# A change to a kernel

A Trainium2 kernel in raw Bass. Each change is traced through the code before it is run; then its result is given, and at the end why.

## The inputs

From the reference program:

~~~python
D_MODEL = 1024
BATCH = 1
SEQ = 512
DEPTH = 2
HGRN_HEADS = 4
HGRN_DK = D_MODEL // (2 * HGRN_HEADS)
HGRN_DV = D_MODEL // (2 * HGRN_HEADS)
RET_HEADS = 4
RET_DK = D_MODEL // (2 * RET_HEADS)
RET_DV = D_MODEL // (2 * RET_HEADS)
LIN_CHUNK = 64
EVEN_COLS = [HGRN_HEADS * HGRN_DK, HGRN_HEADS * HGRN_DK, HGRN_HEADS * HGRN_DV, HGRN_HEADS * HGRN_DV,
             RET_HEADS * RET_DK, RET_HEADS * RET_DK, RET_HEADS * RET_DV, RET_HEADS * RET_DV]
EVEN_MIX_OUT = HGRN_HEADS * HGRN_DV + RET_HEADS * RET_DV
NSA_HD = 64
NSA_HEADS = D_MODEL // NSA_HD
NSA_KV_GROUPS = 2
CMP_BLOCK = 32
CMP_STRIDE = 16
SLC_BLOCK = 64
SLC_TOPN = 16
WINDOW = 512
Q_BLOCK = 128
KVW = NSA_KV_GROUPS * NSA_HD
ODD_COLS = [NSA_HEADS * NSA_HD, KVW, KVW, KVW, KVW, KVW, KVW, 3 * NSA_HEADS]
FFN_HIDDEN = ((8 * D_MODEL // 3 + 255) // 256) * 256
N_EVEN = (DEPTH + 1) // 2
N_ODD = DEPTH // 2
RMS_EPS = 1e-6
NEG_INF = -1e30
FORCE_SCORE = 1e9
GRID_W = 64
CTX_LEN = 256
HEAD_DIM = 64
def setup_inputs(seed=0):
    out = dict(first_inputs(seed))
    for name, value in second_inputs(seed + 1).items():
        if name != "x":
            out[name + "_2"] = value
    return out
def setup_inputs(seed=0):
    import zlib
    import numpy as np
    out = dict(_drawn_inputs(seed))
    spreads = {}
    factors = {'ffn_norm': 2.9,
     'final_norm': 2.957,
     'hgrn_lower_bounds': 8.0,
     'hgrn_out_norm': 5.912,
     'ret_out_norm': 5.916,
     'cmp_pos_k': 64.0,
     'ctx_2': 4.413,
     'ada_b_2': 2.771,
     'diff_lambda_2': 8.0,
     'diff_subln_g_2': 64.0,
     'q_norm_g_2': 39.863,
     'k_norm_g_2': 34.915,
     'conv_b_2': 23.494,
     'cmp_pos_v': 7.491,
     'cmp_w1_k': 4.456,
     'cmp_w2_k': 4.784}
    for name, (base, spread) in spreads.items():
        noise = np.random.default_rng([zlib.crc32(name.encode()), seed]).standard_normal(out[name].shape)
        drawn = base * np.exp(spread * noise) if base else spread * noise
        out[name] = __import__('jax').numpy.asarray(drawn.astype(out[name].dtype))
    for name, factor in factors.items():
        out[name] = (out[name] * factor).astype(out[name].dtype)
    return out
~~~

## The kernel

This version passes the check below. Parts that the changes do not touch are left out, as marked.

~~~python
from contextlib import ExitStack
import numpy as np
import concourse.bass as bass
from concourse import mybir
F32 = mybir.dt.float32
F32R = mybir.dt.float32r
U32 = mybir.dt.uint32
ACT = mybir.ActivationFunctionType
ALU = mybir.AluOpType
AX = mybir.AxisListType
P = 128
T = 512
# ... lines 13 to 15 left out
CTX = 256
NK = CTX + T
# ... lines 18 to 20 left out
CMP_BLOCK, CMP_STRIDE = 32, 16
NC = T // CMP_STRIDE - CMP_BLOCK // CMP_STRIDE + 1
# ... lines 23 to 57 left out
def with_ada(name, first=0):
    if name not in ADA_JOB0:
        return False
    return 0 <= first - ADA_FIRST.get(name, 0) < ADA_PAIRS[name]
def ada_skipped(name):
    return PAIR0[name] + ADA_FIRST.get(name, 0) - ADA_JOB0[name]
def ada_who(name):
    return (1, 0) if ADA_JOB0[name] < ADA_CTX else (0, ADA_CTX)
VEC, _c = {}, 0
for _name, _n in [("mix0", 8), ("mix1", 8), ("ffn0", 8), ("ffn1", 8), ("final", 8), ("lb", 8), ("hgrn_g", 1),
                  ("ret_g", 1), ("ada_b", 96), ("subln", 1), ("qn", 1), ("kn", 1),
                  ("conv_w", 24), ("conv_b", 8), ("ln_g", 32), ("ln_b", 32), ("lam", 4)]:
    VEC[_name] = _c
    _c += _n
NVEC = _c
TAB, _c = {}, 0
for _name, _n in [("ident", P), ("ones", P), ("half_ones", P), ("eps", 1)]:
    TAB[_name] = _c
    _c += _n
NTAB = _c
LEVELS = (1, 2, 4, 8, 16, 32, 64)
HGRN_TAB = P * (1 + len(LEVELS))
RET_TAB = HEADS_L * T
NCP = 32
SLOPES = [2.0 ** (-8.0 * (h + 1) / NSA_HEADS) for h in range(NSA_HEADS)]
def counts_before(step):
    at, before = 0, {}
    for name, _ in PLAN:
        before[name] = at
        at += step(name)
    return before
HIDDEN_BEFORE = counts_before(lambda n: 8 if n[:3] == "mlp" and "up" in n or n == "conv_in"
                              else PAIRS[n] if "up" in n else 0)
G_BEFORE = counts_before(lambda n: 8 if n in ("mix_in", "nsa_in", "attn_in", "conv_in") else 0)
MIX_UNITS = 32
MIX_F, MIX_Q, MIX_V, MIX_GATE, MIX_RV, MIX_RQK, MIX_RG = 0, 4, 8, 12, 16, 20, 28
GRAM_AFTER = {8: 0, 10: 1, 11: 2, 13: 3, 15: 4, 17: 5, 19: 6, 21: 7, 22: 8, 24: 9}
TURN_AFTER = {9: 0, 10: 1, 11: 2, 12: 3, 17: 4, 18: 5, 19: 6, 20: 7}
def mix_bank(u):
    return u if u < 2 else u + 4 if u < 4 else u % 2
NSA_JOBS = 8 * TT * 2
ATT_JOBS = 32
ATT_UNITS = [("aq", m) for m in range(4)] + [("bq", m) for m in range(4)] + [("bk", 0), ("bv", 0)]
ATT_UNITS += [("ak", m) for m in range(4)] + [("av", m) for m in range(4)]
ATT_CTX = 8
ROPE_TILES = ATT_UNITS[0:4] + ATT_UNITS[10:11] + ATT_UNITS[4:8] + ATT_UNITS[11:14] + ATT_UNITS[8:9]
NORM_TILES = ATT_UNITS[4:9]
ROPE_AT = {4: (0,), 5: (1,), 6: (2,), 7: (3,), 11: (4,), 12: (5, 6), 13: (7, 8), 14: (9, 10), 15: (11, 12)}
SWAP_HALVES = [*range(16, 32), *range(16)]
V_BANK = (6, 4, 6, 6, 6)
TURNS = [[j] if j < 16 else [16 + 2 * (j - 16), 17 + 2 * (j - 16)] for j in range(ATT_JOBS)]
N_TURNS = 48
def out_tile(t):
    return t // 4 if t < 16 else 4 + (t - 16) // 8
O_READY_AT = {(4 * (u + 1) if u < 4 else 17 + 8 * (u - 3)): (u, (4 * (u + 1) if u < 4 else 16 + 8 * (u - 3)) - 1)
              for u in range(7)}
def row(ap):
    return ap.rearrange("p (a n) -> p a n", a=1)
def program(nc, dram, out):
    with ExitStack() as ctx:
        def sem(name):
            return ctx.enter_context(nc.semaphore(name))
        cursor = [nc.sbuf_base]
        cursor[0] = (cursor[0] + 63) // 64 * 64
        def size_of(shape):
            n = 4
            for k in shape[1:]:
                n *= k
            return (n + 63) // 64 * 64
        def sb(name, shape, dt=F32):
            t = nc.alloc_sbuf_tensor_at(name, shape, dt, offset=cursor[0])
            cursor[0] += size_of(shape)
            return t
        def overlay(prefix, items, start=0):
            at, made = ARENA + start, {}
            for name, shape in items:
                made[name] = nc.alloc_sbuf_tensor_at(prefix + name, shape, F32, offset=at)
                at += size_of(shape)
            assert at <= LIMIT, (prefix, at - LIMIT)
            return made
        LIMIT = nc.sbuf_usable_end() if callable(nc.sbuf_usable_end) else nc.sbuf_usable_end
        x = sb("x", [P, KT, T])
        H_AT = cursor[0]
        h_hi, h_lo = sb("h_hi", [P, KT, T], F32R), sb("h_lo", [P, KT, T], F32R)
        G_HI_AT = cursor[0]
        g_hi = sb("g_hi", [P, KT, T], F32R)
        G_LO_AT = cursor[0]
        g_lo = sb("g_lo", [P, KT, T], F32R)
        w_raw = [sb(f"w_raw{s}", [P, KT, P]) for s in range(2)]
        w_hi = [sb(f"w_hi{s}", [P, KT, P], F32R) for s in range(2)]
        w_lo = [sb(f"w_lo{s}", [P, KT, P], F32R) for s in range(2)]
        ada_raw = sb("ada_raw", [P, D])
        ada_col = sb("ada_col", [P, 1])
        tab = sb("tab", [P, NTAB])
        vec = sb("vec", [P, NVEC])
        mod = sb("mod", [P, 96, 2])
        sb_aux = sb("aux", [P, 64])
        ln_cols = sb("ln_cols", [P, 64])
        ARENA = cursor[0]
        banks = ctx.enter_context(nc.psum_tensor("banks", [P, 8, T], F32))
        psum = [banks[:, b, :] for b in range(8)]
        def table(name, rows=P, cols=P):
            return tab[0:rows, TAB[name]:TAB[name] + cols]
        ident, ones, half_ones = (table(n) for n in ("ident", "ones", "half_ones"))
# ... lines 162 to 190 left out
                return A["k"][:, n, :], A["q"][:, n, :], A["gate"][:, n, :]
            return late_o[:, n - 4, :], A["v"][:, n - 4, :], late_gate[:, n - 4, :]
        S, end = place("nsa_", ARENA, [
            ("qs", [P, NSA_HEADS, T], F32R), ("ks", [P, 2, 2, 2, T], F32R), ("tmp", [P, 2, T], F32),
            ("raw", [P, 2, T], F32), ("r2", [P, 2, 2, T], F32), ("flat", [P, 2, CMP_STRIDE, 2, NC], F32),
            ("v", [P, 2, TT, 2, NSA_D], F32), ("vz", [P, 4, 2, NSA_D], F32), ("kc", [P, 2, 2, NCP], F32R),
            ("gates", [P, TT, 48], F32), ("hid_k", [NSA_D, 2 * NC], F32), ("hid_v", [NSA_D, 2, 4, NCP], F32),
            ("cm", [P, 16], F32), ("cr", [P, 16], F32), ("nm", [P, 2, 2], F32), ("sum", [P, 2, 2], F32),
            ("r", [P, 2, 2], F32), ("pt", [P, 2, 2, T], F32)])
        ROW_SCALE_AT = (LIMIT - 4 * T) // 64 * 64
        assert end <= ROW_SCALE_AT, end - ROW_SCALE_AT
        row_scale = nc.alloc_sbuf_tensor_at("row_scale", [P, T], F32, offset=ROW_SCALE_AT)[:]
        S2, end = place("nsa2_", ARENA + 4 * T * (NSA_HEADS + 8 + 2 + 2),
                        [("pct", [P, 4, TT, P], F32), ("pc", [P, 2, 16, NCP], F32)])
        assert end <= ARENA + 4 * T * (NSA_HEADS + 8 + 2 + 2 + 4) + size_of([P, 2, CMP_STRIDE, 2, NC])
        S3, end = place("nsa3_", H_AT, [("e", [P, 3, 2, T], F32), ("pt", [P, 2, 2, T], F32), ("bias", [P, 4, T], F32)])
        assert end <= G_HI_AT
        S4, end = place("nsa4_", G_HI_AT, [("w1", [P, 2, CMP_STRIDE, NSA_D], F32), ("gw", [P, KT, P], F32),
                                           ("small", [P, 2 * T // 2], F32), ("dist", [P, T], F32)])
        assert end <= G_LO_AT
        S5, end = place("nsa5_", G_LO_AT, [("gw_hi", [P, KT, P], F32R), ("gw_lo", [P, KT, P], F32R),
                                           ("cbias", [P, 4, TT * 4, NCP], F32)])
        assert end <= G_LO_AT + 4 * KT * T
        def turned_probs(i):
            return (S3, S)[i // 2 % 2]["pt"][:, i % 2]
        S["gt"] = S["tmp"][:, 0, :]
        dist, cbias = S4["dist"][:], S5["cbias"]
        cmp_pos = S4["small"][:, 0:2 * CMP_STRIDE].rearrange("p (b c) -> p b c", b=2)
        w2_k = S4["small"][0:NSA_D, 32:32 + P]
        w2_v = S4["small"][0:NSA_D, 32 + P:32 + P + NSA_D]
        cvalid = S4["small"][:, 224:224 + TT * NCP].rearrange("p (q c) -> p q c", q=TT)
        C_BANK, TURN_BANK = (2, 4, 2, 1), (6, 7, 6, 7)
        def slope_table(h):
            return S["raw"][:, h, :] if h < 2 else S3["bias"][:, h % 4, :]
        c_row = place("rows_", ARENA + 28 * 4 * T, [("c", [P, 2, D], F32)])[0]["c"]
        W4, _ = place("more_", ROW_SCALE_AT - 4 * 4 * D, [(f"w_{part}{s}", [P, KT, P], F32R) for s in (2, 3)
                                                          for part in ("hi", "lo")])
        w_hi += [W4["w_hi2"], W4["w_hi3"]]
        w_lo += [W4["w_lo2"], W4["w_lo3"]]
        keep = [("aq", [P, 4, T]), ("bq", [P, 4, T]), ("ak", [P, 4, NK]), ("bk", [P, 2, NK]),
                ("av", [P, KEY_TILES, T]), ("bv", [P, KEY_TILES, P]), ("ao", [P, 4, T]), ("lam", [P, 4]),
                ("nm", [P, 2, 2]), ("sum", [P, 2, 2]), ("r", [P, 2, 2])]
        B2 = overlay("attn_", keep)
        ATT_HIGH = sum(size_of(shape) for _, shape in keep)
        B3 = overlay("attn1_", [("ctx", [P, KT, CTX]), ("avt", [P, 4, NK]), ("bvt", [P, NK]), ("bkt", [P, NK]),
                                ("rope", [P, 2, T]), ("sq", [P, NK]), ("rstd", [P, NK])], ATT_HIGH)
        B4, end = place("attn2_", H_AT, [("e", [P, 3, 2, NK], F32), ("comb", [P, 2, NK], F32), ("pt", [P, 2, NK], F32)])
        assert end <= G_HI_AT
        def probs(t):
            return B4["comb" if t >= 16 and t % 4 > 1 else "pt"][:, t % 2, :]
        for name, at, tiles_of in (("rstd", 0, 4), ("osq", 16 * T, 4), ("o", 32 * T, 2)):
            B4[name] = place(f"attn3_{name}", ARENA + ATT_HIGH + at, [(name, [P, tiles_of, T], F32)])[0][name]
        C = overlay("conv_", [("u", [P, T + 2]), ("c", [P, T]), ("y", [P, KT, T]), ("hid", [P, 2, T])])
        cosines, sines = B3["rope"][:, 0, :], B3["rope"][:, 1, :]
        zeros = B3["sq"][:]
        w_loaded = [sem(f"w_loaded{s}") for s in range(2)]
        w_hi_done, w_lo_done = sem("w_hi_done"), sem("w_lo_done")
        unit_done = sem("unit_done")
        bank_free = [sem(f"bank_free{s}") for s in range(2)]
        vec_in, tab_in, x_in = sem("vec_in"), sem("tab_in"), [sem(f"x_in{q}") for q in range(4)]
        mask_in, gamma_in = sem("mask_in"), sem("gamma_in")
        out_done = sem("out_done")
        dve_step, act_step = sem("dve_step"), sem("act_step")
        c_silu, c_hi, c_ready = sem("c_silu"), sem("c_hi"), sem("c_ready")
        ada_loaded, ada_done, ada_taken = sem("ada_loaded"), sem("ada_done"), sem("ada_taken")
        row_in = sem("row_in")
        acc_done = sem("acc_done")
        s1_done, s2_done = sem("s1_done"), sem("s2_done")
        rope_c, rope_ln, bk_copied = sem("rope_c"), sem("rope_ln"), sem("bk_copied")
        var_done, diag_done, scale_done, pool_step = (sem(n) for n in ("var_done", "diag_done", "scale_done",
                                                                      "pool_step"))
        sq_done, stat_done = sem("sq_done"), sem("stat_done")
        y_done, y_hi, h_ready = sem("y_done"), sem("y_hi"), sem("h_ready")
        hid_done, hid_hi, g_ready = sem("hid_done"), sem("hid_hi"), sem("g_ready")
        hg_f, hg_k, hg_sig, hg_log, hg_cum, hg_q = (sem(n) for n in ("hg_f", "hg_k", "hg_sig", "hg_log", "hg_cum",
                                                                   "hg_q"))
        hg_gate, reset_done, adj_done = sem("hg_gate"), sem("reset_done"), sem("adj_done")
        lb_m, lb_e, tr_done, tr_copied = sem("lb_m"), sem("lb_e"), sem("tr_done"), sem("tr_copied")
        lv_d0, lv_d1, lv_e, lv_x0, lv_x1, lv_gram, lv_kept = (sem(n) for n in ("lv_d0", "lv_d1", "lv_e", "lv_x0",
                                                                              "lv_x1", "lv_gram", "lv_kept"))
        o_sum, o_sq, o_stat, o_done, o_hi = (sem(n) for n in ("o_sum", "o_sq", "o_stat", "o_done", "o_hi"))
        root_done, o_root, o_ln = sem("root_done"), sem("o_root"), sem("o_ln")
        nsa_in, att_in, ctx_in, ctx_h = sem("nsa_in"), sem("att_in"), sem("ctx_in"), sem("ctx_h")
        vt_done, vt_copied, gl_done, gl_ready = sem("vt_done"), sem("vt_copied"), sem("gl_done"), sem("gl_ready")
        flat_done, cmp_sum, cmp_act, cmp_out, cmp_kept = (sem(n) for n in ("flat_done", "cmp_sum", "cmp_act",
                                                                          "cmp_out", "cmp_kept"))
        c_s, c_sub, c_exp, c_p, c_turned, c_kept = (sem(n) for n in ("c_s", "c_sub", "c_exp", "c_p", "c_turned",
                                                                    "c_kept"))
        n_s, n_max, n_exp, n_p, n_t, n_tk, n_o = (sem(n) for n in ("n_s", "n_max", "n_exp", "n_p", "n_t", "n_tk",
                                                                  "n_o"))
        n_hi = sem("n_hi")
        a_s, a_max, a_exp, a_p, a_t, a_tk, a_o, a_hi = (sem(n) for n in ("a_s", "a_max", "a_exp", "a_p", "a_t",
                                                                        "a_tk", "a_o", "a_hi"))
        shift_done, mean_done, xc_done, x_new = sem("shift_done"), sem("mean_done"), sem("xc_done"), sem("x_new")
        rope_sq, rope_st, rope_root, rope_n, rope_done = (sem(n) for n in (
            "rope_sq", "rope_st", "rope_root", "rope_n", "rope_done"))
# ... lines 287 to 298 left out
        turned = banks[:, 6:8, :].rearrange("p b t -> p (b t)")[:, 0:NK]
# ... lines 300 to 342 left out
        def two_banks(b):
            return banks[:, b:b + 2, :].rearrange("p b t -> p (b t)")[:, 0:NK]
# ... lines 345 to 370 left out
        def _(pool):
# ... lines 372 to 387 left out
            def centred_sums(r, tiles=range(KT)):
# ... lines 389 to 391 left out
                for k in tiles:
                    if 0 < k < KT - 2:
                        for src, acc, done, base, _, _ in both:
                            pool.wait_ge(done, base + k + 1)
                            landed(pool.tensor_tensor(acc[:], src[:, 0, :] if k == 1 else acc[:], src[:, k, :], ALU.add))
                    if k == KT - 2:
                        for half in range(2):
                            cols = half_cols(half)
                            for src, acc, _, _, done, base in both:
                                pool.wait_ge(done, 2 * (base + half) + 1)
                                pool.tensor_tensor(acc[:, cols], acc[:, cols], src[:, k, cols], ALU.add)\
# ... lines 403 to 410 left out
            def nsa_side():
                p0 = PAIR0["nsa_in"]
                def add_positions(kv):
                    pool.wait_ge(nsa_in, 64)
                    pool.wait_ge(bank_free[kv], p0 + 2)
                    for g in range(2):
                        src = S["r2"][:, kv, g, :].rearrange("p (i c) -> p c i", c=CMP_STRIDE)[:, :, 0:NC]
                        pos = cmp_pos[:, kv, :].rearrange("p (c o) -> p c o", o=1).broadcast_to([P, CMP_STRIDE, NC])
                        pool.tensor_tensor(S["flat"][:, kv, :, g, :], src, pos, ALU.add).then_inc(flat_done, 1)
# ... lines 420 to 513 left out
        def _(act):
# ... lines 515 to 521 left out
            def split_hi(i, s):
# ... lines 523 to 525 left out
                act.activation(w_hi[s][:], w_raw[s][:], ACT.Copy).then_inc(w_hi_done, 1)
            def split_hi_to(slot, i, s, done):
                act.wait_ge(w_loaded[s], 16 * i + 16)
                act.wait_ge(unit_done, done)
                act.activation(w_hi[slot][:], w_raw[s][:], ACT.Copy).then_inc(w_hi_done, 1)
# ... lines 531 to 535 left out
            def load_ada(name, i, first):
                if with_ada(name, first):
# ... lines 538 to 545 left out
            def pairs(name, body, first=0, count=None):
                p0 = PAIR0[name] + first
# ... lines 548 to 554 left out
                with act.Fori(p0, p1 - tail) as i:
                    for s in range(2):
                        split_next(i, s)
                        if s == 0:
                            load_ada(name, i, first)
# ... lines 560 to 564 left out
            def pairs_ahead(name, body, first=0, count=None, table=False):
                p0 = PAIR0[name] + first
# ... lines 567 to 572 left out
                if p1 - 1 > p0:
                    with act.Fori(p0, p1 - 1) as i:
                        load_ada(name, i, first)
# ... lines 576 to 579 left out
                load_ada(name, p1 - 1, first)
# ... lines 581 to 596 left out
            def scaled_squares(r, gain):
                def body(i, s, m):
                    act.wait_ge(bank_free[s], i + 1)
                    xm = x[:, bass.ds(m, 1), :]
                    act.activation(h_hi[:, bass.ds(m, 1), :], xm, ACT.Copy,
# ... lines 602 to 638 left out
            def head_squares(n):
                o, osq, _ = head(n)
                act.wait_ge(o_sum, n + 1)
                act.activation(o, psum[2 + n % 4], ACT.Copy).then_inc(o_sq, 1)
# ... lines 643 to 649 left out
            def head_high(n):
                act.wait_ge(o_done, n + 1)
                act.activation(g_hi[:, n, :], A["o"][:, n % 2, :], ACT.Copy).then_inc(o_hi, 1)
            def first_high(k):
                act.wait_ge(x_in[k // 2], 16)
                act.activation(h_hi[:, k, :], x[:, k, :], ACT.Copy, scale=v("mix0", k)).then_inc(y_hi, 1)
# ... lines 656 to 664 left out
            def keep_turned(m):
                act.wait_ge(tr_done, m + 1)
                act.activation((A["v"] if m < 4 else A["rv"])[:, m % 4, :], psum[6 + m % 2], ACT.Copy)\
# ... lines 668 to 753 left out
            def ffn(layer, groups, after=None):
                for g, w in enumerate(groups):
                    name = f"ffn{layer}_up{g}"
                    def gate(i, s, m, base=HIDDEN_BEFORE[name]):
# ... lines 758 to 760 left out
                        else:
                            h = i - PAIR0[name]
                            act.wait_ge(hid_done, base + h + 1)
                            act.activation(g_hi[:, bass.ds(h, 1), :], row(F["hid"][:, 0, :]), ACT.Copy)\
# ... lines 765 to 776 left out
            act.activation(S5["gw_hi"][:], S4["gw"][:], ACT.Copy).then_inc(gw_hi, 1)
            def keys_high(b):
                act.wait_ge(bank_free[b], p0 + 3)
                for g in range(2):
                    for half in range(2):
                        act.activation(S["ks"][64 * half:64 * half + 64, b, 0, g, :],
                                       S["tmp"][64 * g:64 * g + 64, b, :], ACT.Copy).then_inc(k_hi, 1)
            def queries_high(m):
                act.wait_ge(bank_free[m % 2], p0 + 4 + m // 2)
                for half in range(2):
                    rows = slice(64 * half, 64 * half + 64)
                    act.activation(S["qs"][rows, 2 * m + half, :], S["tmp"][rows, m % 2, :], ACT.Copy).then_inc(q_hi, 1)
# ... lines 789 to 791 left out
            def keep_cmp_probs(b):
                act.wait_ge(c_turned, b + 1)
                act.activation(S2["pct"][:, b], psum[TURN_BANK[b]].rearrange("p (q n) -> p q n", q=TT), ACT.Copy)\
                   .then_inc(c_kept, 1)
            for u in range(2, 14):
# ... lines 797 to 813 left out
                if u == 7:
                    act.wait_ge(cmp_out, 1)
                    act.activation(S["kc"][:, 0, :, 0:NC], psum[6][:, 0:2 * NC].rearrange("p (g n) -> p g n", g=2),
                                   ACT.Copy).then_inc(kc_hi, 1)
# ... lines 818 to 827 left out
            for j in range(NSA_JOBS + 2):
# ... lines 829 to 836 left out
                if j > 1:
                    i = j - 2
                    W = P * ((i // 2) % TT + 1)
                    for b in range(2):
# ... lines 841 to 843 left out
                        act.activation(turned_probs(i)[:, b, 0:W], psum[6 + b][:, 0:W], ACT.Copy).then_inc(n_tk, 1)
# ... lines 845 to 853 left out
                if j > 1:
# ... lines 855 to 857 left out
                    if i % 8 == 2 and i > 8:
                        m = i // 8 - 1
                        act.wait_ge(n_o, 8 * (m + 1))
                        act.activation(g_hi[:, m, :], psum[m % 2], ACT.Copy).then_inc(n_hi, 1)
            act.wait_ge(n_o, NSA_JOBS)
            act.activation(g_hi[:, 7, :], psum[1], ACT.Copy).then_inc(n_hi, 1)
# ... lines 864 to 879 left out
            def close_halves(name, r, body):
# ... lines 881 to 901 left out
                def chunk(half, c):
# ... lines 903 to 913 left out
                    if more:
                        act.wait_ge(h_mod, halves_before(r, half, KT) + 2 * c + 2)
                        act.activation(h_hi[:, two, cols], N["sq"][:, two, cols], ACT.Copy).then_inc(y_hi, 1)
# ... lines 917 to 960 left out
            def settle_first(i, s, m):
                act.activation(x[:, bass.ds(m, 1), :], N["xc"][:, bass.ds(m, 1), :], ACT.Copy,
# ... lines 963 to 967 left out
            for k in range(KT):
                act.wait_ge(ctx_h, k + 1)
                act.activation(g_hi[:, k, 0:CTX], B3["ctx"][:, k, :], ACT.Copy).then_inc(c_hi, 1)
# ... lines 971 to 973 left out
                if u > 1:
                    act.wait_ge(rope_st, u - 1)
                act.activation((B3["sq"] if u % 2 == 0 else B3["rstd"])[:, 0:raw.shape[1]], raw, ACT.Square)\
                   .then_inc(rope_sq, 1)
            def logarithms(us):
                act.wait_ge(x_new, KT)
                for u in us:
                    act.wait_ge(rope_st, u + 1)
                    act.activation(rope_scale(u), rope_sums(u), ACT.Ln, bias=eps, scale=1.0 / 64).then_inc(rope_ln, 1)
            def inverse_roots(us):
                act.wait_ge(rope_ln, us[-1] + 1)
                for u in us:
                    act.activation(rope_scale(u), rope_scale(u), ACT.Exp, scale=-0.5).then_inc(rope_root, 1)
            def copy_keys(n):
                g, half = n // 2, n % 2
                act.wait_ge(rope_done, len(ROPE_TILES))
                act.activation(B2["bk"][64 * half:64 * half + 64, g, :], B3["bkt"][64 * g:64 * g + 64, :], ACT.Copy)\
                   .then_inc(bk_copied, 1)
            for u in range(2, 18):
                split_next(p0 + u // 2, u % 2)
                if u == 2:
                    act.dma_start(B3["rope"][:], dram["rope_tab"].rearrange("p (c t) -> p c t", c=2)).then_inc(att_in, 16)
                if u < 8:
                    settle_first(p0, 0, u)
                if 5 <= u < 10:
                    square_rows(u - 5)
                if u == 6:
                    act.wait_ge(lam_sum, 1)
                    act.activation(B2["lam"][:, 0:2], psum[7][:, 0:2], ACT.Exp).then_inc(lam_exp, 1)
                if u == 10:
                    logarithms(range(4))
                if u == 11:
                    inverse_roots(range(4))
                if u == 12:
                    logarithms((4,))
                if u == 13:
                    inverse_roots((4,))
            def exponentials(j, b):
                act.wait_ge(a_max, 2 * j + b + 1)
                e = B4["e"][:, j % 3, b, :]
                act.activation(e, e, ACT.Exp, bias=B2["nm"][:, j % 2, b:b + 1], scale=-1.0,
                               accum_out=B2["sum"][:, j % 2, b:b + 1]).then_inc(a_exp, 1)
            def copy_lot(t):
                act.wait_ge(a_t, t + 1)
                if 1 < t < 18:
                    act.wait_ge(a_o, t - 1)
                if t >= 20:
                    act.wait_ge(a_o, t - 3)
                act.activation(probs(t), turned, ACT.Copy).then_inc(a_tk, 1)
                if O_READY_AT.get(t) is not None:
                    u, last = O_READY_AT[t]
                    act.wait_ge(a_o, last + 1)
                    dst = B2["ao"][:, u, :] if u < 4 else g_hi[:, u, :]
                    act.activation(dst, psum[u % 2], ACT.Copy).then_inc(a_hi, 1)
            def head_logarithm(h):
                act.wait_ge(f_stat, h + 1)
                act.activation(B4["rstd"][:, h, :], psum[2 + h], ACT.Ln, bias=eps, scale=1.0 / P).then_inc(f_ln, 1)
            for j in range(ATT_JOBS + 2):
                lots = TURNS[j - 2] if j > 1 else []
                if 4 <= j < 8:
                    copy_keys(j - 4)
                if len(lots) > 1:
                    copy_lot(lots[0])
                    lots = lots[1:]
                if j < ATT_JOBS:
                    if j > 1:
                        act.wait_ge(a_p, TURNS[j - 2][-1] + 1)
                    exponentials(j, 0)
                    exponentials(j, 1)
                if j == ATT_JOBS + 1:
                    head_logarithm(2)
                    head_logarithm(3)
                for t in lots:
                    copy_lot(t)
                if j == ATT_JOBS:
                    head_logarithm(0)
                    head_logarithm(1)
            def head_root(h):
                act.wait_ge(f_ln, h + 1)
                act.activation(B4["rstd"][:, h, :], B4["rstd"][:, h, :], ACT.Exp, scale=-0.5).then_inc(f_root, 1)
            def head_high(h):
                act.wait_ge(f_o, h + 1)
                act.activation(g_hi[:, h, :], B4["o"][:, h % 2, :], ACT.Copy).then_inc(f_hi, 1)
            head_root(0)
            head_root(1)
            act.wait_ge(a_o, N_TURNS)
            act.activation(g_hi[:, 7, :], psum[1], ACT.Copy).then_inc(a_hi, 1)
            head_high(0)
            head_root(2)
            head_high(1)
            head_root(3)
            head_high(2)
            head_high(3)
            load_row()
            last_product("out2", 5)
            def mlp(layer):
                for g in range(4):
                    name = f"mlp{layer}_up{g}"
                    def hidden(i, s, m, base=HIDDEN_BEFORE[name]):
                        act.wait_ge(unit_done, 2 * i + s + 1)
                        act.wait_ge(hid_done, base + m - 1)
                        act.wait_ge(hid_hi, base + m - 1)
                        act.activation(F["act"][:, s, :], psum[s], ACT.Relu).then_inc(bank_free[s], 1)
                        act.wait_ge(bank_free[s], i + 1)
                        act.activation(g_hi[:, bass.ds(m, 1), :], row(F["act"][:, s, :]), ACT.Square).then_inc(hid_hi, 1)
                    if g == 0:
                        body = and_settle(5 + 2 * layer, hidden)
                        open_halves(name, body)
                        if layer == 0:
                            p1 = PAIR0[name] + 1
                            split_next(p1, 0)
# ... lines 1085 to 1096 left out
            def take_c(i, s, m):
                if s == 0:
                    act.wait_ge(unit_done, 2 * i + 1)
                    act.activation(C["c"][:], psum[0], ACT.Copy).then_inc(bank_free[0], 1)
                else:
                    act.wait_ge(bank_free[1], i + 1)
            def gated(i, s, m):
                k = m - 16
                act.wait_ge(hid_done, HIDDEN_BEFORE["conv_in"] + k + 1)
                act.activation(g_hi[:, bass.ds(k, 1), :], row(C["hid"][:, s, :]), ACT.Copy).then_inc(hid_hi, 1)
# ... lines 1107 to 1113 left out
        def _(dve):
# ... lines 1115 to 1132 left out
            def take_ada(name, i, first):
                if with_ada(name, first):
# ... lines 1135 to 1145 left out
            def pairs(name, body, first=0, count=None):
                p0 = PAIR0[name] + first
# ... lines 1148 to 1154 left out
                with dve.Fori(p0, p1 - tail) as i:
                    for s in range(2):
                        split_next(i, s)
                        if s:
                            take_ada(name, i, first)
# ... lines 1160 to 1171 left out
            def scales(r):
# ... lines 1173 to 1176 left out
                eye = ident.rearrange("p (o n) -> p o n", o=1).broadcast_to([P, TT, P])
# ... lines 1178 to 1193 left out
            def split_between(name, r, gain, first):
                p0, p1 = PAIR0[name] + first, PAIR0[name] + PAIRS[name]
# ... lines 1196 to 1522 left out
            def cmp_maximum(b):
# ... lines 1524 to 1527 left out
                if b < 3:
                    parts = banks[:, C_BANK[b]:C_BANK[b] + 2, :].rearrange("p b t -> p (b t)")\
# ... lines 1530 to 1588 left out
            for j in range(NSA_JOBS + 1):
# ... lines 1590 to 1595 left out
                if j < NSA_JOBS:
# ... lines 1597 to 1606 left out
                    for b in range(2):
                        at = (0, b * W) if qi < 2 else (b, 0)
                        scores = banks[:, 4 - 2 * (j % 2) + at[0], at[1]:at[1] + W]
# ... lines 1610 to 1677 left out
            def close_halves(name, part, r, body):
# ... lines 1679 to 1728 left out
                def scale(half):
# ... lines 1730 to 1733 left out
                    eye = ident.rearrange("p (o n) -> p o n", o=1).broadcast_to([P, 2, P])
# ... lines 1735 to 1799 left out
            def ctx_low(k):
                dve.wait_ge(c_hi, k + 1)
                dve.tensor_tensor(g_lo[:, k, 0:CTX], B3["ctx"][:, k, :], g_hi[:, k, 0:CTX].bitcast(F32), ALU.subtract)\
# ... lines 1803 to 1807 left out
            def take_unit(u):
# ... lines 1809 to 1815 left out
                else:
                    dst = {"ak": B2["ak"][:, m, :], "av": B3["avt"][:, m, :], "bk": B3["bkt"][:], "bv": B3["bvt"][:]}[kind]
                    dve.tensor_copy(dst[:, 0:CTX], psum[2 + s][:, 0:CTX])
                    dve.tensor_copy(dst[:, CTX:NK], psum[s]).then_inc(bank_free[s], 1)
# ... lines 1820 to 1876 left out
            for j in range(ATT_JOBS + 1):
                if j < ATT_JOBS:
# ... lines 1879 to 1882 left out
                    for b in range(2):
                        dve.wait_ge(a_s, 2 * j + b + 1)
                        sums = banks[:, 2 + 2 * b:4 + 2 * b, :].rearrange("p a t -> p (a t)")[:, 0:NK]
# ... lines 1886 to 1997 left out
        def _(pe):
# ... lines 1999 to 2016 left out
            def pairs(name, hi, lo, kts=KT, first=0, count=None, fresh=None, r=None):
                p0 = PAIR0[name] + first
# ... lines 2019 to 2028 left out
            def token_sums(acc, first):
                for t in range(TT):
                    mm = pe.matmul(psum[2][:, first + t:first + t + 1], acc[:, t * P:(t + 1) * P], ones[:, 0:1],
# ... lines 2032 to 2047 left out
            def sum_half(r, half):
                bank, cols = stat_half(half), half_cols(half)
                def token_sums_of(acc, first):
                    for t in range(2):
                        mm = pe.matmul(bank[:, first + t:first + t + 1],
# ... lines 2053 to 2127 left out
            def turn_values_of(m):
# ... lines 2129 to 2132 left out
                for t in range(TT):
                    mm = pe.transpose(psum[6 + m % 2][:, t * P:(t + 1) * P], A["stage"][:, u % 2, t * P:(t + 1) * P], ident)
# ... lines 2135 to 2233 left out
            pairs("out0", g_hi, g_lo, first=1)
            def ffn(layer, groups):
                for g, w in enumerate(groups):
# ... lines 2237 to 2239 left out
                    pairs(up, h_hi, h_lo, first=1 if g == 0 else 0)
# ... lines 2241 to 2253 left out
            def turn_values():
                for b in range(2):
                    pe.wait_ge(bank_free[b], p0 + 1)
                    for t in range(TT):
                        mm = pe.transpose(psum[6 + b][:, t * P:(t + 1) * P], S["raw"][:, b, t * P:(t + 1) * P], ident)
                    mm.then_inc(vt_done, 1)
            def turn_gates():
                pe.wait_ge(gt_done, 1)
                for t in range(TT):
                    mm = pe.transpose(psum[3][:, t * P:(t + 1) * P], S["gt"][:, t * P:(t + 1) * P], ident)
# ... lines 2264 to 2306 left out
            def turn_cmp_probs(b):
# ... lines 2308 to 2316 left out
                for qi in range(TT):
                    src = S2["pc"][:, b % 2, 4 * qi:4 * qi + 4, :].rearrange("p h c -> p (h c)")
                    mm = pe.transpose(psum[TURN_BANK[b]][:, qi * P:(qi + 1) * P], src, ident)
# ... lines 2320 to 2338 left out
            for j in range(NSA_JOBS + 5):
# ... lines 2340 to 2347 left out
                if j < NSA_JOBS:
# ... lines 2349 to 2353 left out
                    if qi < 2:
                        both_keys = banks[:, 4 - 2 * (j % 2), 0:2 * W].rearrange("p (b n) -> p b n", b=2)
# ... lines 2356 to 2358 left out
                    else:
                        for b in range(2):
                            for part in range(2):
                                mm = pe.matmul(banks[:, 4 - 2 * (j % 2) + b, 0:W], q, S["ks"][:, b, part, m // 4, 0:W],
                                               start=(part == 0), stop=(part == 1))
                    mm.then_inc(n_s, 1)
                if 3 <= j < NSA_JOBS + 3:
                    i = j - 3
                    qi = (i // 2) % TT
                    for b in range(2):
# ... lines 2369 to 2375 left out
                        for t in range(qi + 1):
                            mm = pe.transpose(psum[6 + b][:, t * P:(t + 1) * P], S3["e"][:, i % 3, b, t * P:(t + 1) * P],
                                              ident)
# ... lines 2379 to 2406 left out
            ctx_hi, ctx_lo = g_hi[:, :, 0:CTX], g_lo[:, :, 0:CTX]
            def attn_unit(i, s, with_ctx):
                moving = [(psum[s], h_hi, h_lo)]
                if with_ctx:
                    moving.append((psum[2 + s][:, 0:CTX], ctx_hi, ctx_lo))
                unit(i, s, moving)
            p0 = PAIR0["attn_in"]
            open_halves("attn_in", 4)
            def square_sums(u):
                kind, m = NORM_TILES[u]
                w = rope_raw(kind, m).shape[1]
                squares = B3["sq"] if u % 2 == 0 else B3["rstd"]
                pe.wait_ge(rope_sq, u + 1)
                if u == 3:
                    pe.wait_ge(lam_exp, 1)
                if u == 4:
                    pe.wait_ge(rope_ln, 2)
                for c0 in range(0, w, T):
                    mm = pe.matmul(rope_sums(u)[:, c0:min(c0 + T, w)], half_ones, squares[:, c0:min(c0 + T, w)],
                                   start=True, stop=True)
                mm.then_inc(rope_st, 1)
            def turn_values_of_unit(n):
                pe.wait_ge(*taken(*(("av", n - 1) if n else ("bv", 0))))
                pe.wait_ge(rope_ln, 4 if n == 0 else 5)
                if n > 1:
                    pe.wait_ge(vt_copied, 2 + (1 if n == 2 else n))
                src = B3["avt"][:, n - 1, :] if n else B3["bvt"][:]
                for t in range(KEY_TILES):
                    mm = pe.transpose(two_banks(V_BANK[n])[:, t * P:(t + 1) * P], src[:, t * P:(t + 1) * P], ident)
                mm.then_inc(vt_done, 1)
            for u in range(2, 18):
                if u == ATT_CTX:
                    pe.wait_ge(c_ready, KT)
                attn_unit(p0 + u // 2, u % 2, u >= ATT_CTX)
                if u == 5:
                    pe.wait_ge(lam_prod, 2)
                    pe.matmul(psum[7][:, 0:2], ones, B2["lam"][:, 2:4], start=True, stop=True).then_inc(lam_sum, 1)
                if 6 <= u < 11:
                    square_sums(u - 6)
                if u in (11, 15, 16, 17):
                    turn_values_of_unit({11: 0, 15: 1, 16: 2, 17: 3}[u])
            for s in range(2):
                pe.wait_ge(bank_free[s], p0 + 9)
            pe.wait_ge(vt_copied, 4)
            pe.wait_ge(rope_done, 12)
            def turn_lot(j, t):
                b = 0 if j < 16 else t % 2
                src = B4["comb"][:, j % 2, :] if j < 16 else B4["e"][:, j % 3, b, :]
                pe.wait_ge(a_p, t + 1)
                if t:
                    pe.wait_ge(a_tk, t)
                for k in range(KEY_TILES):
                    mm = pe.transpose(turned[:, k * P:(k + 1) * P], src[:, k * P:(k + 1) * P], ident)
                mm.then_inc(a_t, 1)
            def add_lot(t):
                u = out_tile(t)
                pe.wait_ge(a_tk, t + 1)
                if t in (8, 12):
                    pe.wait_ge(a_hi, u - 1)
                qi, h = t % 4, t // 4
                o = psum[u % 2][:, qi * P:(qi + 1) * P]
                values = B2["av"][:, :, h * P:(h + 1) * P]
                for k in range(KEY_TILES):
                    mm = pe.matmul(o, values[:, k, :], probs(t)[:, k * P:(k + 1) * P], start=(k == 0),
                                   stop=(k == KEY_TILES - 1))
                mm.then_inc(a_o, 1)
            def add_two_lots(t):
                u = out_tile(t)
                pe.wait_ge(a_tk, t + 2)
                if t in (16, 24):
                    pe.wait_ge(a_hi, u - 1)
                if t in (32, 40):
                    pe.wait_ge(g_ready, G_BEFORE["attn_in"] + u - 5)
                m, qi = (t - 16) // 8, (t - 16) // 2 % 4
                values = B2["bv"][:, :, 64 * (m // 2):64 * (m // 2) + 64]
                for k in range(KEY_TILES):
                    for half in range(2):
                        o = psum[u % 2][64 * half:64 * half + 64, qi * P:(qi + 1) * P]
                        mm = pe.matmul(o, values[:, k, :], probs(t + half)[:, k * P:(k + 1) * P], start=(k == 0),
                                       stop=(k == KEY_TILES - 1))
                        if k == KEY_TILES - 1:
                            mm.then_inc(a_o, 1)
            def head_sums(h):
                if h in (0, 2):
                    pe.wait_ge(a_max, 2 * ATT_JOBS - 1 + h // 2)
                pe.wait_ge(f_sq, h + 1)
                pe.matmul(psum[2 + h], ones, B4["osq"][:, h, :], start=True, stop=True).then_inc(f_stat, 1)
            for j in range(ATT_JOBS + 2):
                if j == 1:
                    turn_values_of_unit(4)
                if j == 2:
                    pe.wait_ge(vt_copied, 7)
                if j == 16:
                    pe.wait_ge(bk_copied, 4)
                if j < ATT_JOBS:
                    qi = j % 4
                    m = j // 4 if j < 16 else (j - 16) // 4
                    for b in range(2):
                        if j:
                            pe.wait_ge(a_max, 2 * j + b - 1)
                        rows = slice(64 * b, 64 * b + 64)
                        q = B2["aq" if j < 16 else "bq"][rows, m, qi * P:(qi + 1) * P]
                        keys = B2["ak"][rows, m, :] if j < 16 else B2["bk"][rows, m // 2, :]
                        for a, (c0, c1) in enumerate(((0, T), (T, NK))):
                            mm = pe.matmul(banks[:, 2 + 2 * b + a, 0:c1 - c0], q, keys[:, c0:c1], start=True, stop=True)
                        mm.then_inc(a_s, 1)
                if j > 1:
                    first = TURNS[j - 2][0]
                    if j == ATT_JOBS + 1:
                        head_sums(2)
                    turn_lot(j - 2, first)
                    if 0 < first < 17:
                        add_lot(first - 1)
                    elif first:
                        add_two_lots(first - 2)
                    if j == ATT_JOBS:
                        head_sums(0)
                        head_sums(1)
                    if j == ATT_JOBS + 1:
                        head_sums(3)
                    if first > 15:
                        turn_lot(j - 2, first + 1)
            add_two_lots(N_TURNS - 2)
            pairs("out2", g_hi, g_lo, fresh=(g_ready, G_BEFORE["attn_in"], (4, 5, 6, 7, 0, 1, 2, 3)), r=5)
            def mlp(layer):
                for g in range(4):
                    if g == 0:
                        open_halves(f"mlp{layer}_up{g}", 5 + 2 * layer)
                    pairs(f"mlp{layer}_up{g}", h_hi, h_lo, first=1 if g == 0 else 0)
                    pairs(f"mlp{layer}_down{g}", g_hi, g_lo, fresh=(hid_lo, 8 * (4 * layer + g), IN_ORDER),
                          r=6 + 2 * layer if g == 3 else None)
            mlp(0)
            open_halves("conv_in", 6)
            pairs("conv_in", h_hi, h_lo, first=1)
            pairs("out3", g_hi, g_lo, fresh=(g_ready, G_BEFORE["conv_in"], IN_ORDER), r=7)
            mlp(1)
def tiles(a, n_in=None):
    k, n = a.shape
    pad = (-k) % D
    if pad:
        a = np.concatenate([a, np.zeros((pad, n), a.dtype)])
    return a.reshape(-1, KT, P, n // P, P).transpose(0, 3, 2, 1, 4).reshape(-1, P, KT * P)
def halves_of_blocks(a, n):
    return np.asarray(a).reshape(2, CMP_STRIDE, NSA_D, n).transpose(0, 2, 1, 3).reshape(P, CMP_STRIDE * n)
def block_validity():
    pos = np.arange(T).reshape(TT, P).T
    end = np.arange(NCP) * CMP_STRIDE + CMP_BLOCK - 1
    far = (pos[:, :, None] - end[None, None, :]).astype(np.float64)
    return ((far >= 0) & (np.arange(NCP) < NC)).astype(np.float32), far
def lay_out(w):
    w = {k: np.asarray(a) for k, a in w.items()}
    u = {}
    hgrn = tiles(w["even_w_in"][0])
    u["mix_in"] = hgrn[[4, 5, 6, 7, 0, 1, 2, 3, *range(8, 16), 24, 25, 26, 27, 16, 20, 17, 21, 18, 22, 19, 23,
                        28, 29, 30, 31]]
    u["out0"] = tiles(w["even_w_out"][0])
    for layer in range(2):
        gate_up, down = tiles(w["ffn_w_gate_up"][layer]), w["ffn_w_down"][layer]
        h0, half = 0, gate_up.shape[0] // 2
        for g, n in enumerate(FFN_GROUPS):
            u[f"ffn{layer}_up{g}"] = np.stack([gate_up[h0:h0 + n], gate_up[half + h0:half + h0 + n]], 1)\
                .reshape(2 * n, P, KT * P)
            u[f"ffn{layer}_down{g}"] = tiles(down[h0 * P:(h0 + n) * P])
            h0 += n
    u["nsa_in"] = tiles(w["odd_w_in"][0][:, :14 * P])[[11, 13, 8, 9, 10, 12, 0, 1, 2, 3, 4, 5, 6, 7]]
    u["out1"] = tiles(w["odd_w_out"][0])
    attn, u["out2"] = tiles(w["attn_w_in_2"][0]), tiles(w["attn_w_out_2"][0])
    u["attn_in"] = attn[[0, 1, 2, 3, 12, 13, 14, 15, 16, 17, 4, 5, 6, 7, 8, 9, 10, 11]]
    for layer in range(2):
        w1, w2 = tiles(w["mlp_w1_2"][layer]), tiles(w["mlp_w2_2"][layer])
# ... lines 2577 to 2648 left out
~~~

## The check

Each version is built for the chip and then run in the instruction-level simulator with its race detector on. The run must end, and the outputs must be finite and agree with the reference within bounds. A version can fail by a data race, a semaphore race, a deadlock, NaN or inf, wrong values, a read of memory that it has not written, or a refusal by the build. The simulator fills memory that was never written with NaN and refuses most reads of bytes that still belong to an earlier tile.

## Change 1, to the kernel above

~~~diff
--- before.py
+++ after.py
@@ -107,6 +107,7 @@
 V_BANK = (6, 4, 6, 6, 6)
 TURNS = [[j] if j < 16 else [16 + 2 * (j - 16), 17 + 2 * (j - 16)] for j in range(ATT_JOBS)]
 N_TURNS = 48
+SPARE_TURNS = 44
 def out_tile(t):
     return t // 4 if t < 16 else 4 + (t - 16) // 8
 O_READY_AT = {(4 * (u + 1) if u < 4 else 17 + 8 * (u - 3)): (u, (4 * (u + 1) if u < 4 else 16 + 8 * (u - 3)) - 1)
@@ -236,6 +237,12 @@
                                 ("rope", [P, 2, T]), ("sq", [P, NK]), ("rstd", [P, NK])], ATT_HIGH)
         B4, end = place("attn2_", H_AT, [("e", [P, 3, 2, NK], F32), ("comb", [P, 2, NK], F32), ("pt", [P, 2, NK], F32)])
         assert end <= G_HI_AT
+        def turn_bank(t):
+            if t < SPARE_TURNS and t % 2:
+                return banks[:, 3:8:2, CTX:T]
+            return banks[:, 6:8, :].rearrange("p b (a n) -> p (b a) n", n=CTX)[:, 0:3, :]
+        def before_turn(t):
+            return t - 2 if t <= SPARE_TURNS else t - 1
         def probs(t):
             return B4["comb" if t >= 16 and t % 4 > 1 else "pt"][:, t % 2, :]
         for name, at, tiles_of in (("rstd", 0, 4), ("osq", 16 * T, 4), ("o", 32 * T, 2)):
@@ -1019,7 +1026,7 @@
                     act.wait_ge(a_o, t - 1)
                 if t >= 20:
                     act.wait_ge(a_o, t - 3)
-                act.activation(probs(t), turned, ACT.Copy).then_inc(a_tk, 1)
+                act.activation(probs(t).rearrange("p (k n) -> p k n", n=CTX), turn_bank(t), ACT.Copy).then_inc(a_tk, 1)
                 if O_READY_AT.get(t) is not None:
                     u, last = O_READY_AT[t]
                     act.wait_ge(a_o, last + 1)
@@ -2453,10 +2460,10 @@
                 b = 0 if j < 16 else t % 2
                 src = B4["comb"][:, j % 2, :] if j < 16 else B4["e"][:, j % 3, b, :]
                 pe.wait_ge(a_p, t + 1)
-                if t:
-                    pe.wait_ge(a_tk, t)
+                if t > 1:
+                    pe.wait_ge(a_tk, before_turn(t) + 1)
                 for k in range(KEY_TILES):
-                    mm = pe.transpose(turned[:, k * P:(k + 1) * P], src[:, k * P:(k + 1) * P], ident)
+                    mm = pe.transpose(turn_bank(t)[:, k // 2, k % 2 * P:k % 2 * P + P], src[:, k * P:(k + 1) * P], ident)
                 mm.then_inc(a_t, 1)
             def add_lot(t):
                 u = out_tile(t)
@@ -2489,6 +2496,8 @@
             def head_sums(h):
                 if h in (0, 2):
                     pe.wait_ge(a_max, 2 * ATT_JOBS - 1 + h // 2)
+                if h == 1:
+                    pe.wait_ge(a_tk, SPARE_TURNS)
                 pe.wait_ge(f_sq, h + 1)
                 pe.matmul(psum[2 + h], ones, B4["osq"][:, h, :], start=True, stop=True).then_inc(f_stat, 1)
             for j in range(ATT_JOBS + 2):
@@ -2515,6 +2524,8 @@
                     if j == ATT_JOBS + 1:
                         head_sums(2)
                     turn_lot(j - 2, first)
+                    if 15 < first < SPARE_TURNS:
+                        turn_lot(j - 2, first + 1)
                     if 0 < first < 17:
                         add_lot(first - 1)
                     elif first:
@@ -2524,7 +2535,7 @@
                         head_sums(1)
                     if j == ATT_JOBS + 1:
                         head_sums(3)
-                    if first > 15:
+                    if first >= SPARE_TURNS:
                         turn_lot(j - 2, first + 1)
             add_two_lots(N_TURNS - 2)
             pairs("out2", g_hi, g_lo, fresh=(g_ready, G_BEFORE["attn_in"], (4, 5, 6, 7, 0, 1, 2, 3)), r=5)
~~~

### Trace

1. The hunks in order.
- `SPARE_TURNS = 44`: a new constant.
- `turn_bank(t)`: odd t below 44 uses `banks[:, 3:8:2, CTX:T]`, that is columns 256:512 of banks 3, 5 and 7. Any other t uses banks 6 and 7, first 768 columns, as [P, 3, 256].
- `before_turn(t)`: t-2 up to t = 44, then t-1.
- `copy_lot` (ACT): the source becomes `turn_bank(t)`, with `probs(t)` viewed as [P, 3, 256].
- `turn_lot` (PE): the wait on `a_tk` loosens from t to `before_turn(t) + 1`, and the destination becomes `turn_bank(t)`.
- `head_sums`: h = 1 also waits `a_tk >= 44`.
- PE main loop: for first = 16..42 the second lot is turned before `add_two_lots`; for first = 44 and 46 it stays after.

2. Shapes and legality. NK = 768 and KEY_TILES is taken as 6, matching 768/128. Tile k goes to group k // 2, column (k % 2)·128, so k = 5 is group 2, columns 128:256. In the main form the groups are bank 6 0:256, bank 6 256:512 and bank 7 0:256, the same 768 columns as `turned`. In the spare form they are banks 3, 5, 7 at 256:512. Each transpose writes 128 fp32 columns inside one bank. The ACT source steps banks in a free dimension and partitions in dim 0. `probs(t)` is contiguous over 768, so [P, 3, 256] keeps the order. Closed.

3. Are the spare bytes free? Scores go to `banks[:, 2 + 2 * b + a, 0:c1 - c0]`: banks 2 and 4 in full, banks 3 and 5 only 0:256. The main turn uses bank 7 only in 0:256. The bytes are disjoint. `turn_values_of_unit(4)` uses banks 6 and 7 in 0:768, and `pe.wait_ge(vt_copied, 7)` precedes t = 0. Byte overlap with the scores does not arise.

4. Reuse of turn slots. t = 0 is main and t = 1 spare, neither with an earlier lot. t = 2 is main and waits `a_tk >= 1`, copy 0. t = 3 is spare and waits 2, copy 1. Middle: t = 25 waits 24, copy 23. t = 43 waits 42, copy 41. t = 44 is main; its predecessor there is 42, and the wait is 43. t = 45 is main after 44, wait 45. t = 46 waits 46 and t = 47 waits 47. ACT increments `a_tk` in lot order. All close.

5. Does the early second turn make a cycle? At j = 18 PE issues turn 16, turn 17, then `add_lot(15)`. ACT `copy_lot(16)` wants `a_t >= 17`, `a_o >= 15` (from `add_lot(14)` at j = 17), and then by `O_READY_AT[16]` `a_o >= 16`, which comes from `add_lot(15)`. That now stands behind turn 17, which wants `a_p >= 18` and `a_tk >= 16`. Copy 15 was done in ACT's step 17. `a_p` 18 comes from job 16, whose exponentials ACT issued at j = 16. The DVE lines that produce `a_p` are left out. No printed edge leads from that `a_p` back to copy 16.

6. Later trips. At first = 24, copy 24 wants `a_o >= 21`; `add_two_lots(20)` at the previous trip brought 22. Copy 25 wants 22, then `a_o >= 24` for `O_READY_AT[25]`, from `add_two_lots(22)`, which wants only `a_tk >= 24`. Turn 25 wants `a_p` 26 and `a_tk` 24. No cycle. At j = 32, `head_sums(1)` wants 44; `add_two_lots(42)` before it already waits `a_tk >= 44`. Copy 43 belongs to ACT's step 31, so it closes. `head_sums(3)` writes bank 5 after that as well.

7. `probs` reuse. Copy t overwrites lot t-4 for t >= 20, with wait `a_o >= t - 3`, which counts lots through t-4. These waits are unchanged, and the source being read from another PSUM slot does not affect them. `turn_lot(first + 1)` reads `e[:, j % 3, 1]`, after `a_p >= first + 2`. Closed.

8. Accumulation bits. A transpose into bank 3 or 5 clears written-bits over the whole bank × quadrant. The scores there are single matmuls with `start=True, stop=True`, so nothing accumulates. The accumulating sums of `add_lot` are in banks 0 and 1. Closed.

9. The remaining question concerns banks rather than bytes: can two engines be in bank 3 or 5 at once? The Trainium skill's page on PSUM says that two different engines in one bank × quadrant at the same time collide even at disjoint columns, reads against reads included, and that a guard must go by bank.
In the old code banks 2 to 5 passed between PE and DVE only, through `a_s` and `a_max`, and banks 6 and 7 between PE and ACT, through `a_t` and `a_tk`. Within this loop each bank had one chain of handovers.

10. Run j = 3. PE waits `a_max >= 5` and writes scores (3,0) to banks 2 and 3, incrementing `a_s` to 7. It waits `a_max >= 6` and writes (3,1) to banks 4 and 5, `a_s` 8. It then runs `turn_lot(1, 1)`, which waits `a_p >= 2`; at t = 1 there is no `a_tk` wait. Its k = 0, 1 transposes write bank 3 columns 256:512, and k = 2, 3 write bank 5.
DVE meanwhile needs only `dve.wait_ge(a_s, 7)` to take `sums`, banks 2 and 3, columns 0:768. Nothing makes `turn_lot(1)` wait for `a_max` 7, and nothing printed makes DVE's read wait for `a_t` 2. All 128 partitions are involved on both sides, so the quadrants coincide. A PE write and a DVE read of bank 3 are unordered.

11. The other pair. ACT `copy_lot(1)` waits `a_t >= 2` and reads banks 3, 5 and 7. PE at j = 4 writes scores (4,0) to bank 3 after `a_max >= 7`; this does not require `a_tk >= 2`. So ACT reading bank 3 and PE writing it are unordered too, as are ACT's copy and DVE's read of scores 3. The same recurs for odd t through 43; at t = 25, j = 22, turn 25 follows the scores of job 22 into banks 3 and 5 directly. The sole new guard, `a_tk >= SPARE_TURNS`, protects only `head_sums(1)`.

12. Could omitted DVE lines close step 10? DVE lines at the head of the iteration and after `sums` are left out, so a DVE wait there is not excluded. They are unchanged, and could not keep PE's scores of job 4 away from ACT's copy of lot 1 unless `a_max` itself depended on `a_tk`. The printed PE waits show no such guard.

13. Weighing. Slots, order, shapes and byte ranges all close, and a byte-only judgement would let the version through. By bank, the spare thirds put PE, ACT and DVE into banks 3 and 5 with no ordering from j = 3 onward, and the overlap is the intended gain. The forecast is a race, met as a PSUM bank conflict in bank 3 or 5; the doubt is whether the detector judges disjoint columns of one bank.

Verdict before the run: it fails with a data race (chance of passing: 37 in 100).

### Result

The version failed with a data race.

~~~text
PsumBankConflict: PSUM bank conflict (core 0): PE WRITE(banks) and the earlier DVE READ(banks) both use PSUM bank 3, partitions 0-31, and nothing orders them: the earlier instruction is DVE instruction #1556 and engine PE is only synchronized with DVE instructions through #1555.
Prior Instruction I-7384 : DVE TENSOR_TENSOR_REDUCE_ADD_MIN wait:S[a_s]>=7 out=[dt.float32@attn2_e_147_set:[[4608, 128], [1, 768]], dt.float32@attn_nm_137_set+2:[[4, 128], [1, 1]]] in=[dt.float32@banks_set+1024:[[4096, 128], [1, 768]], dt.float32@attn1_sq_145_set:[[768, 128], [1, 768]], 300000000000000000000000000000000000000, -1] isa_opcode=174 verify=True op_name=TENSOR_TENSOR_REDUCE_ADD_MIN rd1_en=True subdim=0 shape=CustomDveShape.TTSS imm2=0.0 row=2 perf_max=0 stateful=False 
Current Instruction I-15310 :  PE Matmult wait:S[a_p]>=2 out=[dt.float32@banks_set+1792:[[4096, 128], [1, 128]]] in=[dt.float32@tab_62_set:[[385, 128], [1, 128]], dt.float32@attn2_comb_148_set+768:[[1536, 128], [1, 128]]] start_tensor_calc=True stop_tensor_calc=True is_transpose=True tile_size=(128, 128) tile_position=(0, 0) 
~~~

## Trying a fix

Step 10 found this: PE's `a_p>=2` transpose is lot 1 at column 1792, bank 3; DVE #1556 reads job 3's scores (`a_s>=7`), with PE synchronized only through #1555. Repair must order both directions, including step 11's copies. Bank 7, shared by adjacent lots, needs it too.

~~~diff
--- before.py
+++ after.py
@@ -2463,5 +2463,9 @@
                 if t > 1:
                     pe.wait_ge(a_tk, before_turn(t) + 1)
+                if t < SPARE_TURNS and t % 2:
+                    pe.wait_ge(a_max, 2 * (j + 3))
                 for k in range(KEY_TILES):
+                    if t and k == 4:
+                        pe.wait_ge(a_tk, t)
                     mm = pe.transpose(turn_bank(t)[:, k // 2, k % 2 * P:k % 2 * P + P], src[:, k * P:(k + 1) * P], ident)
                 mm.then_inc(a_t, 1)
@@ -2518,4 +2522,7 @@
                         keys = B2["ak"][rows, m, :] if j < 16 else B2["bk"][rows, m // 2, :]
                         for a, (c0, c1) in enumerate(((0, T), (T, NK))):
+                            if a and j > 3:
+                                before = TURNS[j - 3][-1]
+                                pe.wait_ge(a_tk, before + before % 2)
                             mm = pe.matmul(banks[:, 2 + 2 * b + a, 0:c1 - c0], q, keys[:, c0:c1], start=True, stop=True)
                         mm.then_inc(a_s, 1)
~~~

An odd turn now follows DVE's reads of every score issued; scores enter banks 3 and 5 only after the last odd copy; both turn forms enter bank 7 only after the previous copy. Tiles 0 to 3 still turn ahead. The counts top out at 64 and 42. The risk is a cycle through left-out DVE waits, though exponentials already precede the copies that could feed one. That weighs little. Chance of passing: 83 in 100.

The patched version passed the check.

The patched version passed, so these waits suffice here; the three were not tested apart, and the version was not run on a chip. It cures the fault. "Tiles 0 to 3 still turn ahead" is false in general: scores first wait for the last odd copy, so only odd lots below 44, and lot 44, keep that lead. "64 and 42" omits the bank 7 wait, which reaches 47. From job 4 on, every score matmul but a job's first, which goes to bank 2, gives up its overlap with odd copies.

## Why change 1 failed

The rule is on the Trainium skill's PSUM page: two engines must be ordered by bank and quadrant, not by address. Before the change, lots stayed in banks 6 and 7, outside the score banks, and each turn waited for the previous copy. On hardware the fault matters if accesses overlap in time: the page measured a TensorE write against a VectorE read raising `PSUM_COLLISION`, at disjoint columns too. That timing was not run.

The trace in hindsight. The forecast was right. Step 10 decided it, with the message's exact pair.

Step 9, "banks 2 to 5 passed between PE and DVE only", is false: in the same loop `head_logarithm` on ACT reads `psum[2 + h]` after `f_stat`. Its "one chain of handovers" fails for banks 6 and 7 too: `turn_values_of_unit(4)`, issued at j = 1, hands them on through `vt_done`. Step 11, "protects only `head_sums(1)`", is false: `head_sums(3)`, issued later on PE, is covered too. Its "as are ACT's copy and DVE's read of scores 3" is false as well: ACT runs `exponentials(3, 0)` and `exponentials(3, 1)`, which wait for `a_max` 7 and 8, before `copy_lot(1)`. This takes `a_max` to be raised by DVE's reads of the scores, in lines left out, as the patch's wait on `a_max` does too. Step 1's "turned before `add_two_lots`" is false at first = 16, where `add_lot(15)` follows, as step 5 has it. Step 9 asked only about banks 3 and 5 and missed bank 7: `turn_lot(2, 2)` writes its lower half after `a_tk` >= 1, and no printed wait holds it behind ACT's copy of lot 1, which reads the upper half.

Step 2 took KEY_TILES as 6, and steps 5 and 12 rested on left-out DVE lines. The first result settles step 12 for the DVE read, and step 13's doubt: disjoint columns of one bank are flagged. Step 11's pair, ACT's copy of lot 1 against PE's job 4 scores, is not in the message; the patched version orders it, since those scores wait `a_tk` >= 2 before bank 3.

To carry over. When a change moves an engine's result into unused columns of a PSUM bank, check the waits against every other engine using that bank and quadrant, not only the byte ranges.
